# A change to a kernel

A Trainium2 kernel in raw Bass. Each change is traced through the code before it is run; then its result is given, and at the end why.

## The inputs

From the reference program:

~~~python
D_MODEL = 1024
BATCH = 1
SEQ = 128
DEPTH = 2
DEC_BATCH = 1
DEC_SEQ = 128
PAST_LEN = 128
GRID_W = 64
HD = 64
A_HEADS = 8
A_KV_HEADS = 2
A_GROUP = A_HEADS // A_KV_HEADS
WINDOW = 128
BLK = 128
B_HEADS = 4
B_HD = 64
C_HEADS = 8
C_NOPE = 64
C_ROPE = 32
C_V = 64
Q_LORA = 256
KV_LORA = 128
BRANCH_A = A_HEADS * HD
BRANCH_B = B_HEADS * 2 * B_HD
BRANCH_C = C_HEADS * C_V
IN_SPLITS = (A_HEADS * HD, A_KV_HEADS * HD, A_KV_HEADS * HD,
             B_HEADS * 2 * B_HD, B_HEADS * 2 * B_HD, B_HEADS * 2 * B_HD,
             Q_LORA, KV_LORA, C_ROPE, 3 * D_MODEL)
IN_COLS = sum(IN_SPLITS)
N_EXPERTS = 64
TOP_K = 6
N_GROUPS = 8
TOPK_GROUPS = 4
F_EXPERT = 256
F_SHARED = 256
ROUTED_SCALE = 2.5
QBLK = 128
ROPE_BASE = 10000.0
EPS = 1e-6
NEG = -1e30
kernel_name = "hybrid_diffusion_prefix_trunk_step"
~~~

The reference program's inputs, by name, type and shape:

~~~text
x_prompt: float32 [1, 128, 1024]
x_sample: float32 [1, 128, 1024]
cache_swa_k: float32 [1, 2, 128, 2, 64]
cache_swa_v: float32 [1, 2, 128, 2, 64]
cache_dif_k: float32 [1, 2, 128, 4, 2, 64]
cache_dif_v: float32 [1, 2, 128, 4, 128]
cache_mla_ckv: float32 [1, 2, 128, 128]
cache_mla_kpe: float32 [1, 2, 128, 32]
c: float32 [1, 1024]
c_ctx: float32 [1024]
w_mod: float32 [2, 1024, 6144]
b_mod: float32 [2, 6144]
norm_attn_pre: float32 [2, 1024]
norm_attn_post: float32 [2, 1024]
norm_ffn_pre: float32 [2, 1024]
norm_ffn_post: float32 [2, 1024]
w_in: float32 [2, 1024, 5792]
swa_sink: float32 [2, 8]
dif_lq1: float32 [2, 64]
dif_lk1: float32 [2, 64]
dif_lq2: float32 [2, 64]
dif_lk2: float32 [2, 64]
dif_subln: float32 [2, 128]
mla_q_norm: float32 [2, 256]
mla_w_uq: float32 [2, 256, 768]
mla_kv_norm: float32 [2, 128]
mla_w_ukv: float32 [2, 128, 1024]
w_branch_a: float32 [2, 512, 1024]
w_branch_b: float32 [2, 512, 1024]
w_branch_c: float32 [2, 512, 1024]
w_out: float32 [2, 1024, 1024]
router_w: float32 [2, 1024, 64]
router_bias: float32 [2, 64]
moe_w_gate: float32 [2, 64, 1024, 256]
moe_w_up: float32 [2, 64, 1024, 256]
moe_w_down: float32 [2, 64, 256, 1024]
shared_w_gate: float32 [2, 1024, 256]
shared_w_up: float32 [2, 1024, 256]
shared_w_down: float32 [2, 256, 1024]
~~~

## The kernel

This version passes the check below. Parts that the changes do not touch are left out, as marked.

~~~python
import math
from contextlib import ExitStack
import numpy as np
import concourse.bass as bass
from concourse import mybir
from concourse.bass import ds
F32 = mybir.dt.float32
I32 = mybir.dt.int32
U32 = mybir.dt.uint32
ALU = mybir.AluOpType
ACT = mybir.ActivationFunctionType
X = mybir.AxisListType.X
P = 128
D = 1024
KC = D // P
T = 256
# ... lines 17 to 25 left out
N_EXPERTS, N_GROUPS, TOP_K, TOPK_GROUPS, F_EXPERT = 64, 8, 6, 4, 256
ROUTED_SCALE = 2.5
CAP = 64
ROUNDS_OF_8 = CAP // 8
HALF = D // 2
ROW = D + N_EXPERTS
PAIRS = N_EXPERTS // 2
# ... lines 33 to 38 left out
EXPERT_LOADS = 3 * N_EXPERTS
# ... lines 40 to 54 left out
PASS_STEPS = 17
# ... lines 56 to 59 left out
def rope_tables(dim, rows, first):
    half = dim // 4
# ... lines 62 to 64 left out
    cos, sin, swap = np.ones((P, P), np.float32), np.zeros((P, P), np.float32), np.zeros((P, P), np.float32)
# ... lines 66 to 75 left out
CONSTS = ("ident", "ones", "cos_ab", "sin_ab", "swap_ab", "cos_c", "sin_c", "swap_c")
def constants():
    tables = [np.eye(P, dtype=np.float32), np.ones((P, P), np.float32)]
# ... lines 79 to 81 left out
    tables.append(np.tile(np.eye(N_EXPERTS, dtype=np.float32), (2, 1)))
    tables.append(np.triu(np.ones((P, P), np.float32), 1))
# ... lines 84 to 86 left out
def hybrid_layers(nc, a, o):
    with ExitStack() as ctx:
# ... lines 89 to 92 left out
        PS = ctx.enter_context(nc.psum_tensor("PS", [P, 8, 512], F32))
        ring = sb("ring", [P, RING_SLOTS, 2048])
        xr = sb("xr", [P, 2, D])
        const = sb("const", [P, len(CONSTS) * P + T + N_EXPERTS + P + 4])
        cst = {n: const[:, i * P:(i + 1) * P] for i, n in enumerate(CONSTS)}
        tokkey = const[:, len(CONSTS) * P:len(CONSTS) * P + T]
        stack, ahead, tok_column = (const[:, len(CONSTS) * P + T:][:, i:i + n] for i, n in ((0, N_EXPERTS), (N_EXPERTS, P), (N_EXPERTS + P, 4)))
        ident, ones = cst["ident"], cst["ones"]
# ... lines 101 to 110 left out
        rbias = sb("rbias", [P, N_EXPERTS])
# ... lines 112 to 119 left out
        sel = sb("sel", [P, 2, N_EXPERTS])
        gatew = sb("gatew", [P, 2, N_EXPERTS])
        ranks = sb("ranks", [P, 4])
# ... lines 123 to 171 left out
        rw = view(21760, KC, N_EXPERTS)
# ... lines 173 to 186 left out
        keys = view(15808, T)[0:N_EXPERTS]
        lists = view(16064, CAP)[0:N_EXPERTS]
        keyT = view(16128, PAIRS)
        row_i = view(16160, PAIRS).bitcast(U32)
        shid = view(14656, 2, T)
        first_hot = view(8960, 2, P)
# ... lines 193 to 196 left out
        r_score, r_bias = view(8192, 2, N_EXPERTS), view(8320, 2, N_EXPERTS)
# ... lines 198 to 242 left out
        ranks_done, first_hot_ready, first_done, first_rows = (
            sem("ranks_done"), sem("first_hot_ready"), sem("first_done"), sem("first_rows"))
        list_ready, list_tr, rows_ready = sem("list_ready"), sem("list_tr"), sem("rows_ready")
        xg_in = [sem(f"xg_in{i}") for i in range(XG)]
        xe_tr, xe_ready, gu_done, tanh_ready, hid_ready, hid_tr, hidT_ready, down_done, og_ready, hot_ready = (
            sem("xe_tr"), sem("xe_ready"), sem("gu_done"), sem("tanh_ready"), sem("hid_ready"), sem("hid_tr"),
# ... lines 249 to 265 left out
        def apart(engine):
            engine.sem_inc(taken, 1)
        @block.sync
        def _(sp):
            passes = sp.alloc_register("sp_passes")
            sp.reg_mov(passes, 0)
            for l in range(DEPTH):
                rounds = sp.snap(l * ROUNDS + sp.snap(passes, min_val=0, max_val=8) * PASS_ROUNDS)
# ... lines 274 to 297 left out
                def experts_pass(base, q):
# ... lines 299 to 311 left out
                    sp.wait_ge(spare_used, sp.snap(q * 2) + 1)
# ... lines 313 to 315 left out
                before_l = sp.snap(passes, min_val=0, max_val=8)
                experts_pass(rounds + ROUNDS, before_l)
                sp.wait_ge(npass_ready, l + 1)
                apart(sp)
                npass = sp.value_load(npass_i[0:1, 0:1], min_val=1, max_val=4)
                with sp.If(npass > 1):
                    with sp.Fori(1, npass) as p:
                        q = sp.snap(before_l + p)
                        sp.wait_ge(spare_used, sp.snap(q * 2))
# ... lines 325 to 329 left out
        def _(pool):
# ... lines 331 to 337 left out
            apart(pool)
# ... lines 339 to 342 left out
            for l in range(DEPTH):
                pool.wait_ge(params_free, l + 1)
                apart(pool)
# ... lines 346 to 351 left out
                pool.dma_start(rbias[:], at_layer(a["router_bias"], l).broadcast_to([P, N_EXPERTS])).then_inc(params_in, 16)
                pool.dma_start(lamc[:], at_layer(a["lam_consts"], l).broadcast_to([P, 2])).then_inc(params_in, 16)
                pool.wait_ge(x_ready, (l + 1) * 2)
                apart(pool)
# ... lines 356 to 358 left out
                apart(pool)
# ... lines 360 to 370 left out
                apart(pool)
# ... lines 372 to 374 left out
                apart(pool)
# ... lines 376 to 378 left out
                apart(pool)
                pool.dma_start(at_layer(o["dif_k"][0], l).rearrange("o s h m d -> s (o h m d)"), state[:, 0:512]).then_inc(state_out, 16)
                pool.dma_start(at_layer(o["swa_k"][0], l).rearrange("o s h d -> s (o h d)"), state[:, 512:640]).then_inc(state_out, 16)
                pool.dma_start(at_layer(o["ckv"][0], l).rearrange("o s d -> s (o d)"), state[:, 640:768]).then_inc(state_out, 16)
                pool.dma_start(at_layer(o["kpe"][0], l).rearrange("o s d -> s (o d)"), state[:, 768:800]).then_inc(state_out, 16)
                pool.wait_ge(pv_done, l * UNITS + UNITS)
                apart(pool)
                pool.dma_start(rw.rearrange("p k n -> p (k n)"), at_layer(a["w_router"], l).rearrange("o p n -> p (o n)")).then_inc(rw_in, 16)
                def load_post(which):
                    for t in range(2):
                        pool.dma_start(postb[:, t, :], post_rows[which, t:t + 1, :].broadcast_to([P, D])).then_inc(postb_in, 16)
                pool.wait_ge(rows_out, (l + 1) * MOD_BATCH * 16)
                apart(pool)
                load_post(0)
                pool.wait_ge(wout_done, l * 4 + 4)
                apart(pool)
                pool.memset(xg, 0.0).then_inc(xg_set, 1)
                pool.wait_ge(x1_ready, (l + 1) * 2)
                apart(pool)
                load_post(1)
                for t in range(2):
                    pool.wait_ge(htok_ready, l * 4 + 2 * t + 2)
                    apart(pool)
                    pool.dma_start(table[P * t:P * (t + 1), 0:D], h2x[:, t, 0:D]).then_inc(table_in, 16)
                pool.wait_ge(gw_ready, l + 1)
                apart(pool)
                for t in range(2):
                    pool.dma_start(table[P * t:P * (t + 1), D:ROW], h2x[:, t, D:ROW]).then_inc(table_in, 16)
                pool.wait_ge(npass_ready, l + 1)
                apart(pool)
                npass = pool.value_load(npass_i[0:1, 0:1], min_val=1, max_val=4)
                pool.wait_ge(table_in, (l + 1) * 64)
                pool.wait_ge(xg_set, l + 1)
# ... lines 412 to 418 stand in the diff
                            pool.wait_ge(rows_ready, q + 1)
                            apart(pool)
                        if g >= XG:
                            pool.wait_ge(hid_ready, q * N_EXPERTS + 2 * (g - XG + 1))
                            apart(pool)
                        pool.indirect_dma_start(xg[:, g % XG, :], None, table, bass.IndirectOffsetOnAxis(ap=row_i[:, g:g + 1], axis=0),
                                                bounds_check=T - 1, oob_is_err=False).then_inc(xg_in[g % XG], 16)
                pool.reg_add(passes, passes, npass)
            pool.wait_ge(state_out, DEPTH * 6 * 16)
            for t, name in enumerate(("y_prompt", "y_sample")):
                pool.wait_ge(x_ready, DEPTH * 2 + t + 1)
                apart(pool)
                pool.dma_start(o[name][0], xr[:, t, :]).then_inc(y_out, 16)
            pool.wait_ge(y_out, 32)
        @block.tensor
        def _(pe):
            crow = view(2048, D)
            def transpose(out, in_, n=P):
                return pe.transpose(out, in_, ident[0:n, 0:n])
            pe.sem_inc(ring_free, RING_SLOTS)
            pe.wait_ge(consts_in, 16)
            pe.wait_ge(start_in, 32)
            transpose(PS[:, 4, 0:2 * KC], crow[0:2 * KC, 0:P], 2 * KC).then_inc(start_tr, 1)
            pe.wait_ge(cond_ready, 2)
            passes = pe.alloc_register("pe_passes")
            pe.reg_mov(passes, 0)
            for l in range(DEPTH):
                before_l = pe.snap(passes, min_val=0, max_val=8)
                def arrived(n):
                    pe.wait_ge(ring_in[n % RING_SLOTS], (l * ROUNDS + n // RING_SLOTS + 1) * 16)
                def arrived_pair(n, base):
                    count = base + (n // RING_SLOTS + 1)
                    pe.wait_ge(pair_in[n % RING_SLOTS // 2], count * 16)
                def normalised(call, t, src, bank, frees=0):
                    pe.wait_ge(xn_ready, l * 4 + (2 * call + t + 1))
                    for c in range(KC):
                        last = transpose(PS[:, bank + c // 4, (c % 4) * P:(c % 4 + 1) * P], src[:, t, c * P:(c + 1) * P])
                        if c == 0 and frees:
                            release(last, frees)
                        if c % 4 == 3:
                            last.then_inc(xn_tr, 1)
                def release(first, loads=1):
                    first.then_inc(ring_free, loads)
                MOD_BANK = (1, 5, 6)
                def mod_batch(batch, frees=0):
                    group, half = divmod(batch, 2)
                    for g in range(MOD_BATCH):
                        arrived(L_MOD[batch] + g)
                    for k in range(KC):
                        for g in range(MOD_BATCH):
# ... lines 469 to 471 left out
                            if k == 0 and g == 0 and frees:
                                release(last, frees)
                            if k == KC - 1 and (half == 0 or g < 3):
                                release(last)
                    if half:
                        last.then_inc(mod_done, 1)
                def mod_transposes(group, quarters, frees=0):
                    pe.wait_ge(mod_staged, l * 3 + group + 1)
                    for i, q_ in enumerate(quarters):
                        last = transpose(PS[:, MOD_BANK[group], q_ * P:(q_ + 1) * P], mod_rows[:, group, q_ * P:(q_ + 1) * P])
                        if i == 0 and frees:
                            release(last, frees)
# ... lines 484 to 502 left out
                def project(j, n, releases=1, parts=(0, 1)):
# ... lines 504 to 507 left out
                    for m in parts:
                        for k in range(KC):
                            last = pe.matmul(PS[:, j % 2, m * T:(m + 1) * T], w[:, k, m * P:(m + 1) * P], hT[:, k, :],
                                             start=(k == 0), stop=(k == KC - 1))
                            if m == 0 and k == 0 and releases:
                                release(last)
                    if 1 in parts:
                        last.then_inc(z_done, 1)
                for j in range(2):
# ... lines 517 to 519 left out
                    for m in range(2):
                        for k in range(KC):
# ... lines 522 to 528 left out
                            if j == 1 and m == 0 and k == 0:
                                release(last)
# ... lines 531 to 560 left out
                def project_rows(j, n):
# ... lines 562 to 564 left out
                    for t in range(2):
                        for k in range(KC):
                            last = pe.matmul(PS[:, j % 2, t * T:(t + 1) * T], hT[:, k, t * P:(t + 1) * P], w[:, k, :],
                                             start=(k == 0), stop=(k == KC - 1))
                            if t == 0 and k == 0:
                                release(last)
# ... lines 571 to 575 left out
                for k in range(KC):
                    last = pe.matmul(PS[:, 0, 0:T], w_kvk[:, k, 0:P], hT[:, k, :], start=(k == 0), stop=(k == KC - 1))
                    if k == 0:
                        release(last)
# ... lines 580 to 602 left out
                for c in range(2):
                    last = pe.matmul(PS[:, 7, 0:T], ones, sq_lora[:, c, :], start=(c == 0), stop=(c == 1))
# ... lines 605 to 609 left out
                pe.matmul(PS[:, 7, 0:T], ones, sq_lora[:, 2, :], start=True, stop=True).then_inc(ssq_ready, 1)
# ... lines 611 to 615 left out
                for i in range(4):
                    b = prep_bank(7 + i)
                    for h in range(2):
                        for k in range(2):
                            last = pe.matmul(PS[0:C_QK, b, h * T:(h + 1) * T], w[:, k, (2 * i + h) * C_QK:(2 * i + h + 1) * C_QK],
                                             qcn[:, k, :], start=(k == 0), stop=(k == 1))
                            if i == 0 and h == 0 and k == 0:
                                release(last)
# ... lines 624 to 643 left out
                def scores(u):
# ... lines 645 to 652 left out
                    for i in range(n):
# ... lines 654 to 658 left out
                        elif br == "B":
                            j, m = divmod(i, 2)
# ... lines 661 to 703 left out
                def branch_part(j, n):
                    half, jj = divmod(j, 4)
# ... lines 706 to 712 left out
                    for k in range(4):
                        last = pe.matmul(PS[:, b + n // 2, (n % 2) * T:(n % 2 + 1) * T], w[:, k, jj * P:(jj + 1) * P], src[:, k, :],
                                         start=(k == 0), stop=(k == 3))
                        if n == 0 and k == 0 and jj == 0:
                            release(last, 1 if half == 0 else 3)
# ... lines 718 to 748 left out
                for t in range(2):
                    for half in range(2):
                        for k in range(KC):
# ... lines 752 to 758 left out
                            if t == half and k == 0:
                                release(last, 2 if t else 3)
                        last.then_inc(wout_done, 1)
                def tile_ready(t, k):
                    if t == 0 or k < 4:
                        pe.wait_ge(h_act, l * 20 + 8 + 8 * t + k + 1)
                    else:
                        pe.wait_ge(h_dve, l * 12 + 8 + k - 3)
                def router(t):
                    if t:
                        pe.wait_ge(parts_ready, l * 2 + 1)
                    for k in range(KC):
                        tile_ready(t, k)
                        side = (k % 2) * N_EXPERTS
                        last = pe.matmul(PS[side:side + N_EXPERTS, 3, t * P:(t + 1) * P], rw[:, k, :], h2T[:, k, t * P:(t + 1) * P],
                                         start=(k < 2), stop=(k >= KC - 2), skip_group_check=True)
                    last.then_inc(router_done, 1)
                def logits(t):
                    pe.wait_ge(parts_ready, l * 2 + t + 1)
                    pe.matmul(PS[:, 1, t * N_EXPERTS:(t + 1) * N_EXPERTS], partials[:, t, :], stack, start=True, stop=True).then_inc(logits_done, 1)
                def token_rows(t, half):
                    for c in range(4):
                        last = transpose(PS[:, 4 + 2 * t + half, c * P:(c + 1) * P], h2T[:, 4 * half + c, t * P:(t + 1) * P])
                    last.then_inc(htok_tr, 1)
                def shared_gate_up(t, steps=range(KC)):
                    for k in steps:
                        if t == 0 and k % 4 == 0:
                            arrived(L_SH + k // 4)
                        last = pe.matmul(PS[:, 2 + t, :], h2T[:, k, t * P:(t + 1) * P], wide(L_SH + k // 4)[:, k % 4, :],
                                         start=(k == 0), stop=(k == KC - 1))
                        if t == 1 and k == 4:
                            release(last)
                    if k == KC - 1:
                        last.then_inc(shared_gu, 1)
                def shared_transposes(t):
# ... lines 794 to 799 stand in the diff
                        arrived(L_SH + 2)
                    pe.wait_ge(shid_ready, l * 2 + t + 1)
                    pe.wait_ge(htok_ready, l * 4 + 2 * t + 2)
                    for half in range(2):
                        for f in range(2):
                            last = pe.matmul(PS[:, 4 + 2 * t + half, :], shid[:, f, t * P:(t + 1) * P],
                                             down_slot(L_SH + 2)[:, f, half * HALF:(half + 1) * HALF],
                                             start=(f == 0), stop=(f == 1), skip_group_check=True)
                    return last
                normalised(1, 0, xn2, 0, frees=2)
                pe.wait_ge(rw_in, (l + 1) * 16)
                router(0)
                for half in range(2):
                    token_rows(0, half)
                shared_gate_up(0, range(3))
                normalised(1, 1, xn2, 6)
                shared_gate_up(0, range(3, 5))
                logits(0)
                router(1)
                shared_gate_up(0, range(5, 6))
                logits(1)
# ... lines 821 to 829 stand in the diff
                pe.matmul(PS[:, 0, r0 + 2:r0 + 4], ahead, sel[:, 1, 0:2], start=True, stop=False, skip_group_check=True)
                pe.matmul(PS[:, 0, r0 + 2:r0 + 4], ones, sel[:, 0, 0:2], start=False, stop=True, skip_group_check=True).then_inc(ranks_done, 1)
# ... lines 832 to 838 stand in the diff
                pe.wait_ge(npass_ready, l + 1)
                apart(pe)
                npass = pe.value_load(npass_i[0:1, 0:1], min_val=1, max_val=4)
                with pe.Fori(0, npass) as p:
                    q = pe.snap(before_l + p)
                    base = pe.snap(q * PASS_ROUNDS)
                    done = pe.snap(q * N_EXPERTS)
                    pairs = pe.snap(q * PAIRS)
                    pe_gathers = [pe.snap(q * (16 * len(range(i, PAIRS, XG)))) for i in range(XG)]
                    spare_twice = [pe.snap(q * 64 + 32 * i) for i in (1, 2)]
                    spare_once = [pe.snap(q * 32 + 16 * i) for i in (1, 2)]
                    def in_ring(g, part):
                        return 6 * (g - sum(g > s for s in SPARE_PAIRS)) + 2 * part
                    def landed(g, part):
                        if g not in SPARE_PAIRS:
                            arrived_pair(in_ring(g, part), base)
                        else:
                            use = SPARE_PAIRS.index(g)
                            pe.wait_ge(spare_in[part], spare_twice[use] if part == 2 else spare_once[use])
                    def weights_of(g, part, e, k):
                        w = spare[part][e] if g in SPARE_PAIRS else ring[:, in_ring(g, part) % RING_SLOTS + e, :]
                        return w.rearrange("p (k c) -> p k c", k=k)
                    def used(g, last):
                        if g not in SPARE_PAIRS:
                            release(last, 2)
                    def transpose_lists():
                        pe.wait_ge(list_ready, q + 1)
                        apart(pe)
                        for e in range(2):
                            last = pe.matmul(PS[e * CAP:(e + 1) * CAP, 2, 0:PAIRS], lists, ident[0:N_EXPERTS, e:N_EXPERTS:2],
                                             start=True, stop=True)
                        last.then_inc(list_tr, 1)
# ... lines 871 to 878 stand in the diff
                                w = weights_of(g, k // 4, e, 4)
                                last = pe.matmul(PS[e * CAP:(e + 1) * CAP, 0, :], xe[:, k, e * CAP:(e + 1) * CAP], w[:, k % 4, :],
                                                 start=(k == 0), stop=(k == KC - 1), skip_group_check=True)
                                if e == 0 and k == 4:
                                    used(g, last)
                                if e == 0 and k == 0 and g >= 1:
                                    used(g - 1, last)
                                    if g - 1 in SPARE_PAIRS:
                                        last.then_inc(spare_used, 1)
                        last.then_inc(gu_done, 1)
                    def transpose_hidden(g):
                        pe.wait_ge(hid_ready, done + (2 * g + 2))
                        for f in range(2):
                            last = transpose(PS[:, 0, f * P:(f + 1) * P], hid_rows[:, f * P:(f + 1) * P])
                            if f == 0 and g == 0:
                                release(last, 2)
                        last.then_inc(hid_tr, 1)
                    def down(g):
                        landed(g, 2)
                        pe.wait_ge(hidT_ready, pairs + (g + 1))
                        if g >= 1:
                            pe.wait_ge(og_ready, done + 2 * g)
                        for half in range(2):
                            for f in range(2):
                                for e in range(2):
                                    w = weights_of(g, 2, e, 2)
                                    last = pe.matmul(PS[e * CAP:(e + 1) * CAP, 2 + half, :], hid[:, f, e * CAP:(e + 1) * CAP],
                                                     w[:, f, half * HALF:(half + 1) * HALF], start=(f == 0), stop=(f == 1), skip_group_check=True)
                            last.then_inc(down_done, 1)
                    def transpose_inputs(g, half, frees=0):
                        bank = 3 if g == 0 and half else 1
                        if half == 0:
                            pe.wait_ge(xg_in[g % XG], pe_gathers[g % XG] + 16 * (g // XG + 1))
                        if g >= 1:
                            pe.wait_ge(xe_ready, done + (2 * g + half))
                        for c in range(4):
                            last = transpose(PS[:, bank, c * P:(c + 1) * P], xg[:, g % XG, (4 * half + c) * P:(4 * half + c + 1) * P])
                            if c == 0 and frees:
                                used(g - 1, last)
                        last.then_inc(xe_tr, 1)
                    def combine(g, t, frees=0):
                        if t == 0:
                            pe.wait_ge(hot_ready, pairs + (g + 1))
                        for half in range(2):
                            pe.wait_ge(og_ready, done + (2 * g + half + 1))
                            last = pe.matmul(PS[:, 4 + 2 * t + half, :], hot[:, t * P:(t + 1) * P], og[:, half * HALF:(half + 1) * HALF],
                                             start=False, stop=True, skip_group_check=True)
# ... lines 926 to 944 stand in the diff
                        combine(g - 1, 0, frees=0 if more else 2)
                        transpose_hidden(g)
                        if more:
                            transpose_inputs(g + 1, 1)
                        combine(g - 1, 1)
                        down(g)
                    for t in range(2):
                        combine(PAIRS - 1, t, frees=0 if t else 2)
                pe.reg_add(passes, passes, npass)
        @block.scalar
        def _(act):
            def bank(b):
                return PS[:, b, :]
            def halves(b):
                return b.rearrange("p (m t) -> p m t", m=2)
            act.wait_ge(start_tr, 1)
            act.activation(condE[:], PS[:, 4, 0:2 * KC].rearrange("p (t k) -> p k t", t=2), ACT.Exp, scale=-1.0).then_inc(cond_exp, 1)
            passes = act.alloc_register("act_passes")
            act.reg_mov(passes, 0)
            for l in range(DEPTH):
                before_l = act.snap(passes, min_val=0, max_val=8)
                def squares(dst, src):
                    act.activation(dst, src, ACT.Square).then_inc(sq_ready, 1)
                def sum_of_squares(i, src, junk):
                    act.activation(junk, src, ACT.Square, accum_out=sums[:, i:i + 1]).then_inc(sum_done, 1)
                def tile_banks(t):
                    return PS[:, 4 + 2 * t:6 + 2 * t, :].rearrange("p b n -> p (b n)")
                def modulate(call, dst, t, b, scale, shift, n):
                    act.wait_ge(mod_ready, l * 2 + call + 1)
                    for c in range(n):
                        if c % 4 == 0:
                            act.wait_ge(xn_tr, l * 8 + (4 * call + 2 * t + c // 4 + 1))
                        act.activation(dst[:, c, t * P:(t + 1) * P], PS[:, b + c // 4, (c % 4) * P:(c % 4 + 1) * P], ACT.Identity,
                                       scale=scale[:, c, t:t + 1], bias=shift[:, c, t:t + 1]).then_inc(h_act, 1)
                def projected(j):
                    act.wait_ge(z_done, l * Z_JOBS + j + 1)
                    return bank(j % 2)
                for t in range(2):
                    act.wait_ge(x_ready, l * 2 + t + 1)
                    sum_of_squares(t, xr[:, t, :], xn1[:, t, :])
                def stage_mod(group):
                    act.wait_ge(mod_done, l * 3 + group + 1)
# ... lines 987 to 1020 left out
                def exponentiate(u):
# ... lines 1022 to 1029 left out
                    for i in range(n):
                        m, j = divmod(i, n // 2)
# ... lines 1032 to 1084 left out
                take_partials(0)
                residual_sums(1)
                for half in range(2):
                    take_rows(0, half)
                modulate(1, h2T, 1, 6, pre2, modT[:, 24:32, :], 4)
                take_partials(1)
                act.wait_ge(logits_done, l * 2 + 2)
                act.activation(r_score, bank(1)[:, 0:2 * N_EXPERTS].rearrange("p (t e) -> p t e", t=2), ACT.Tanh, scale=0.5).then_inc(route_exp, 1)
                shared_gate(0)
                for half in range(2):
                    take_rows(1, half)
                shared_gate(1)
                take_shared(0)
                take_shared(1)
                act.wait_ge(npass_ready, l + 1)
                apart(act)
                npass = act.value_load(npass_i[0:1, 0:1], min_val=1, max_val=4)
                with act.Fori(0, npass) as p:
                    q = act.snap(before_l + p)
                    done = act.snap(q * N_EXPERTS)
                    pairs = act.snap(q * PAIRS)
                    def take_inputs(g, half):
                        act.wait_ge(xe_tr, done + (2 * g + half + 1))
                        act.activation(xe[:, 4 * half:4 * half + 4, :].rearrange("p k s -> p (k s)"), bank(3 if g == 0 and half else 1), ACT.Copy).then_inc(xe_ready, 1)
                    def half_tanh(g):
                        act.wait_ge(gu_done, pairs + (g + 1))
                        if g >= 1:
                            act.wait_ge(hid_ready, done + 2 * g)
                        act.activation(th, PS[:, 0, 0:2 * P], ACT.Tanh, scale=0.5).then_inc(tanh_ready, 1)
                    def take_out(g, half):
                        act.wait_ge(down_done, done + (2 * g + half + 1))
                        act.activation(og[:, half * HALF:(half + 1) * HALF], bank(2 + half), ACT.Copy).then_inc(og_ready, 1)
# ... lines 1117 to 1126 stand in the diff
                            for half in range(2):
                                take_inputs(g + 1, half)
                        for half in range(2):
                            take_out(g, half)
                for t in range(2):
                    act.wait_ge(comb_done[t], (before_l + npass) * PAIRS)
                    sum_of_squares(6 + t, tile_banks(t), moe_scaled[:, t, :])
                act.reg_add(passes, passes, npass)
        @block.vector
        def _(dve):
            ve = nc.vector
            class Chain:
                def __init__(self, semaphore, base):
                    self.semaphore, self.base, self.n = semaphore, base, 0
                def __call__(self, ins, own=False):
                    self.add(ins)
                    dve.wait_ge(self.semaphore, self.base + self.n)
                    if own:
                        apart(dve)
                def add(self, ins):
                    self.n += 1
                    ins.then_inc(self.semaphore, 1)
            start = Chain(start_step, 0)
            dve.wait_ge(cond_exp, 1)
            start(ve.tensor_scalar(condE[:], condE[:], 1.0, None, ALU.add))
            start(ve.reciprocal(condE[:], condE[:]))
            dve.wait_ge(start_tr, 1)
            ve.memset(condT[:, :, 2:32], 0.0).then_inc(cond_ready, 1)
            ve.tensor_tensor(condT[:, :, 0:2], PS[:, 4, 0:2 * KC].rearrange("p (t k) -> p k t", t=2), condE[:], ALU.mult).then_inc(cond_ready, 1)
            dve.sem_inc(params_free, 1)
            passes = dve.alloc_register("dve_passes")
            dve.reg_mov(passes, 0)
            for l in range(DEPTH):
                before_l = dve.snap(passes, min_val=0, max_val=8)
# ... lines 1161 to 1169 left out
                def inverse_root(var, y, t):
                    step(ve.tensor_scalar(t.bitcast(I32), var.bitcast(I32), 1, None, ALU.arith_shift_right))
                    step(ve.tensor_scalar(y.bitcast(I32), t.bitcast(I32), -1.0, float(0x5F3759DF), ALU.mult, ALU.add))
# ... lines 1173 to 1177 left out
                def row_root(i, eps=EPS):
# ... lines 1179 to 1181 left out
                    step(ve.tensor_scalar(y.bitcast(I32), var.bitcast(I32), -0.5, float(0x5F3759DF), ALU.mult, ALU.add))
# ... lines 1183 to 1191 left out
                def add_normalised(i, t, rows, rows_in, done, eps):
# ... lines 1193 to 1196 left out
                    ve.tensor_tensor(xr[:, t, :], xr[:, t, :], rows[:, t, :], ALU.add).then_inc(done, 1)
# ... lines 1198 to 1386 left out
                both = [P, 2, N_EXPERTS]
                FAR = 3.0e38
                for v in (r_gs[:, :, 8:12], r_mask[:, :, N_EXPERTS:N_EXPERTS + 2]):
# ... lines 1390 to 1396 left out
                dve.wait_ge(vector_step, step.base + step.n)
                tops = r_top.rearrange("p (t g) k -> p t g k", t=2)
                step(ve.tensor_tensor(r_gs[:, :, 0:8], tops[:, :, :, 0], tops[:, :, :, 1], ALU.add), own=True)
                for t in range(2):
                    step.add(ve.max(r_g8[:, t, :], r_gs[:, t, 0:8]))
                dve.wait_ge(vector_step, step.base + step.n)
                step(ve.memset(r_g8[:, :, TOPK_GROUPS:8], -FAR), own=True)
                for t in range(2):
                    step.add(ve.match_replace(out=r_grep[:, t, :], in_to_replace=r_g8[:, t, :], in_values=r_gs[:, t, :], imm_value=FAR))
                dve.wait_ge(vector_step, step.base + step.n)
                step(ve.tensor_scalar(r_gm, r_grep[:, :, 0:8], FAR / 2, 2e30, ALU.is_ge, ALU.mult))
                for t in range(2):
                    grouped = [P, N_GROUPS, 8]
                    step(ve.scalar_tensor_tensor(out=r_mask[:, t, 0:N_EXPERTS].rearrange("p (g k) -> p g k", g=8), in0=per_column(r_gm[:, t, :], grouped, 2),
                                                 scalar=-1e30, in1=r_bias[:, t, :].rearrange("p (g k) -> p g k", g=8), op0=ALU.add, op1=ALU.min), own=True)
                for t in range(2):
                    step.add(ve.max(r_m8[:, t, :], r_mask[:, t, 0:N_EXPERTS]))
                dve.wait_ge(vector_step, step.base + step.n)
                step(ve.memset(r_m8[:, :, TOP_K:8], -FAR), own=True)
                for t in range(2):
                    step.add(ve.match_replace(out=r_mrep[:, t, :], in_to_replace=r_m8[:, t, :], in_values=r_mask[:, t, :], imm_value=FAR))
                dve.wait_ge(vector_step, step.base + step.n)
                ve.tensor_scalar(sel[:], r_mrep[:, :, 0:N_EXPERTS], FAR / 2, None, ALU.is_ge).then_inc(sel_ready, 1)
                dve.wait_ge(sel_ready, l + 1)
                step(ve.tensor_tensor(gatew[:], r_score, sel[:], ALU.mult))
                step(ve.reduce_sum(r_sum, gatew[:], X))
                step(ve.reciprocal(r_sum, r_sum))
                step(ve.tensor_scalar(r_sum, r_sum, 0.5 * ROUTED_SCALE, None, ALU.mult))
                ve.tensor_tensor(h2x[:, :, D:ROW], gatew[:], per_column(r_sum, both, 2), ALU.mult).then_inc(gw_ready, 1)
                shared_hidden(0)
                dve.wait_ge(ranks_done, l + 1)
# ... lines 1428 to 1438 stand in the diff
                npass = dve.value_load(npass_i[0:1, 0:1], min_val=1, max_val=4)
                dve.sem_inc(params_free, 1)
                assert step.n == VECTOR_STEPS, step.n
                with dve.Fori(0, npass) as p:
                    q = dve.snap(before_l + p)
# ... lines 1444 to 1455 stand in the diff
                            pstep(ve.max(eight, keys), own=True)
                        else:
# ... lines 1458 to 1472 stand in the diff
                                                op0=ALU.add, op1=ALU.mult).then_inc(expert_step, 1)
                        dve.wait_ge(expert_step, pairs + (g + 1))
                        for e in range(2):
                            rows = slice(e * CAP, (e + 1) * CAP)
                            ve.scalar_tensor_tensor(out=hid_rows[rows], in0=PS[rows, 0, 2 * P:4 * P],
                                                    scalar=xg[rows, g % XG, D + 2 * g + e:D + 2 * g + e + 1], in1=act_g[rows],
                                                    op0=ALU.mult, op1=ALU.mult).then_inc(hid_ready, 1)
                    def spread(g):
                        if g >= 1:
                            dve.wait_ge(comb_done[1], pairs + g)
                        ve.tensor_scalar(hot, tokkey, keyT[:, g:g + 1], None, ALU.is_equal).then_inc(hot_ready, 1)
# ... lines 1484 to 1493 stand in the diff
                    add_normalised(6 + t, t, moe_scaled, 2, x_ready, EPS)
                assert step.n == TAIL_STEPS, step.n
def rows_by_partition(w):
    rows, n = w.shape[-2:]
    lead = w.shape[:-2]
    v = w.reshape(*lead, rows // P, P, n)
    return np.ascontiguousarray(np.moveaxis(v, -3, -2)).reshape(*lead, P, rows // P * n)
def pack_blocks(w):
    out = np.zeros((DEPTH, LOADS, P, 2048), np.float32)
    for l in range(DEPTH):
        def put(n, matrix):
            packed = rows_by_partition(matrix)
            out[l, n, :, :packed.shape[-1]] = packed
        for batch in range(6):
            for g in range(MOD_BATCH):
                put(L_MOD[batch] + g, w["w_mod"][l][:, 256 * (MOD_BATCH * batch + g):256 * (MOD_BATCH * batch + g + 1)])
        w_in = w["w_in"][l]
        for j in range(2):
            heads = [w_in[:, QA + 256 * (m % 2) + HD * (2 * j + m // 2):][:, :HD] for m in range(4)]
            put(L_QA[j], np.concatenate(heads, axis=1))
        for n, c0 in ((L_KVA, KA), (L_QD[0], QD), (L_QD[1], QD + 256), (L_KD[0], KD), (L_KD[1], KD + 256),
                      (L_VD[0], VD), (L_VD[1], VD + 256), (L_QC, QC)):
            put(n, w_in[:, c0:c0 + 256])
        for j in range(2):
            put(L_GL01 + j, w_in[:, GL + 256 * j:GL + 256 * (j + 1)])
        put(L_UQ, w["mla_w_uq"][l])
        for j in range(10):
            put(L_GL + j, w_in[:, GL + 256 * (j + 2):GL + 256 * (j + 3)])
        for half in range(2):
            for b, name in enumerate(("w_branch_a", "w_branch_b", "w_branch_c")):
                put(L_BR + 3 * half + b, w[name][l][:, 512 * half:512 * half + 512])
# ... lines 1525 to 1537 left out
def pack_experts(w):
    gate_up = np.concatenate([w["moe_w_gate"], w["moe_w_up"]], axis=3)
    gate_up = gate_up.reshape(DEPTH, N_EXPERTS, 2, 4, P, 2 * F_EXPERT).transpose(0, 1, 2, 4, 3, 5).reshape(DEPTH, N_EXPERTS, 2, P, 2048)
    down = rows_by_partition(w["moe_w_down"]).reshape(DEPTH, N_EXPERTS, 1, P, 2048)
    parts = np.concatenate([gate_up, down], axis=2).reshape(DEPTH, PAIRS, 2, 3, P, 2048)
    return np.ascontiguousarray(parts.transpose(0, 1, 3, 4, 2, 5)).reshape(DEPTH, PAIRS, 3, P, 4096)
# ... lines 1544 to 1568 left out
~~~

## The check

Each version is built for the chip and then run in the instruction-level simulator with its race detector on. The run must end, and the outputs must be finite and agree with the reference within bounds. A version can fail by a data race, a semaphore race, a deadlock, NaN or inf, wrong values, a read of memory that it has not written, or a refusal by the build. The simulator fills memory that was never written with NaN and refuses most reads of bytes that still belong to an earlier tile. The race detector takes semaphore waits and drains, with what follows from them, as order. Queue order serves between TensorE's matmuls and transposes, except in the row-tile case below; on another engine it does not order a compute instruction's write after an earlier compute instruction's read, whatever the distance. It also counts as data races, when nothing orders them, two engines on one PSUM bank and 32-partition quadrant, reads included; two matmuls from different row tiles of one tiling mode into one bank and quadrant; and two Pool instructions in which different Q7 cores both read or both write the same 16 partitions, the cores being counted from each operand's start partition. A wait on an engine's compute instruction covers its earlier compute instructions. Most reads of SBUF or PSUM bytes last written under another tensor's name are refused, padding included.

## Change 1, to the kernel above

~~~diff
--- before.py
+++ after.py
@@ -412,7 +412,7 @@
                 apart(pool)
                 with pool.Fori(0, npass) as p:
                     q = pool.snap(pool.snap(passes, min_val=0, max_val=8) + p)
-                    pool.wait_ge(first_rows, q + 1)
+                    pool.wait_ge(first_rows, pool.snap(q + l) + 1)
                     apart(pool)
                     for g in range(PAIRS):
                         if g == 1:
@@ -794,6 +794,8 @@
                     pe.wait_ge(shared_hid, l * 2 + t + 1)
                     for f in range(2):
                         last = transpose(PS[:, 2 + t, f * P:(f + 1) * P], sh_rows[:, t, f * P:(f + 1) * P])
+                        if t == 0 and f == 0:
+                            release(last)
                     last.then_inc(shid_tr, 1)
                 def shared_down(t):
                     if t == 0:
@@ -821,9 +823,9 @@
                 shared_gate_up(0, range(6, KC))
                 for half in range(2):
                     token_rows(1, half)
-                shared_gate_up(1)
+                shared_gate_up(1, range(5))
                 pe.wait_ge(sel_ready, l + 1)
-                release(pe.matmul(PS[:, 0, 0:N_EXPERTS], ones, sel[:, 0, :], start=True, stop=False))
+                pe.matmul(PS[:, 0, 0:N_EXPERTS], ones, sel[:, 0, :], start=True, stop=False)
                 pe.matmul(PS[:, 0, 0:N_EXPERTS], ones, sel[:, 1, :], start=False, stop=True)
                 r0 = N_EXPERTS
                 pe.matmul(PS[:, 0, r0:r0 + 2], ahead, sel[:, 0, 0:2], start=True, stop=True, skip_group_check=True)
@@ -832,7 +834,14 @@
                 for t in range(2):
                     last = transpose(PS[0:N_EXPERTS, 1, P + t * P:P + (t + 1) * P], sel[:, t, :])
                 last.then_inc(keys_tr, 1)
+                shared_gate_up(1, range(5, KC))
+                def first_tokens():
+                    for t in range(2):
+                        last = pe.matmul(PS[:, 1, 0:2], first_hot[:, t, :], tok_column[:, 2 * t:2 * t + 2], start=(t == 0), stop=(t == 1))
+                    last.then_inc(first_done, 1)
                 shared_transposes(0)
+                pe.wait_ge(first_hot_ready, pe.snap(before_l + l) * 4 + 4)
+                first_tokens()
                 shared_down(0)
                 shared_transposes(1)
                 release(shared_down(1))
@@ -871,8 +880,6 @@
                     def gate_up(g):
                         pe.wait_ge(xe_ready, done + (2 * g + 2))
                         for k in range(KC):
-                            if g == 0 and k == 3:
-                                transpose_lists()
                             for e in range(2):
                                 if k % 4 == 0 and e == 0:
                                     landed(g, k // 4)
@@ -926,19 +933,21 @@
                             if half == 0 and frees:
                                 release(last, frees)
                         last.then_inc(comb_done[t], 1)
-                    pe.wait_ge(first_hot_ready, (q + 1) * 4)
-                    for t in range(2):
-                        last = pe.matmul(PS[:, 1, 0:2], first_hot[:, t, :], tok_column[:, 2 * t:2 * t + 2], start=(t == 0), stop=(t == 1))
-                    last.then_inc(first_done, 1)
                     for half in range(2):
                         transpose_inputs(0, half)
+                    transpose_lists()
                     gate_up(0)
                     transpose_hidden(0)
+                    transpose_inputs(1, 0)
                     down(0)
-                    for half in range(2):
-                        transpose_inputs(1, half)
+                    transpose_inputs(1, 1)
+                    uses = pe.snap(q + l)
                     for g in range(1, PAIRS):
                         more = g + 1 < PAIRS
+                        if not more:
+                            pe.wait_ge(xe_ready, done + (2 * g + 2))
+                            pe.wait_ge(first_hot_ready, uses * 4 + 8)
+                            first_tokens()
                         gate_up(g)
                         if more:
                             transpose_inputs(g + 1, 0, frees=2)
@@ -1117,10 +1126,10 @@
                     for half in range(2):
                         take_inputs(0, half)
                     half_tanh(0)
+                    take_inputs(1, 0)
                     for half in range(2):
                         take_out(0, half)
-                    for half in range(2):
-                        take_inputs(1, half)
+                    take_inputs(1, 1)
                     for g in range(1, PAIRS):
                         half_tanh(g)
                         if g + 1 < PAIRS:
@@ -1428,11 +1437,21 @@
                 step(ve.tensor_scalar(ranks[:], PS[:, 0, N_EXPERTS:N_EXPERTS + 4], -1.0, float(T), ALU.mult, ALU.add))
                 dve.wait_ge(keys_tr, l + 1)
                 step(ve.tensor_tensor(keys, PS[0:N_EXPERTS, 1, P:P + T], tokkey[0:N_EXPERTS], ALU.mult))
+                def first_tokens():
+                    for j in range(4):
+                        t, e = divmod(j, 2)
+                        ve.tensor_scalar(first_hot[:, t, e * CAP:(e + 1) * CAP], tokkey[:, 0:CAP], ranks[:, j:j + 1], sel[:, t, e:e + 1],
+                                         ALU.is_equal, ALU.mult).then_inc(first_hot_ready, 1)
+                def first_row(uses):
+                    dve.wait_ge(first_done, uses + 1)
+                    ve.tensor_scalar(row_i[:, 0:1], PS[:, 1, 0:1], -1.0, float(T), ALU.mult, ALU.add).then_inc(first_rows, 1)
+                first_tokens()
                 step(ve.reduce_max(r_most, PS[:, 0, 0:N_EXPERTS], X))
                 step(ve.tensor_scalar(r_np, r_most, CAP + 0.5, 1.0, ALU.is_gt, ALU.add))
                 for k in (2, 3):
                     step(ve.scalar_tensor_tensor(out=r_np, in0=r_most, scalar=k * CAP + 0.5, in1=r_np, op0=ALU.is_gt, op1=ALU.add))
                 ve.tensor_copy(npass_i[:], r_np).then_inc(npass_ready, 1)
+                first_row(dve.snap(before_l + l))
                 shared_hidden(1)
                 dve.wait_ge(npass_ready, l + 1)
                 apart(dve)
@@ -1444,12 +1463,6 @@
                     done = dve.snap(q * N_EXPERTS)
                     pairs = dve.snap(q * PAIRS)
                     pstep = Chain(pass_step, q * PASS_STEPS)
-                    for j in range(4):
-                        t, e = divmod(j, 2)
-                        ve.tensor_scalar(first_hot[:, t, e * CAP:(e + 1) * CAP], tokkey[:, 0:CAP], ranks[:, j:j + 1], sel[:, t, e:e + 1],
-                                         ALU.is_equal, ALU.mult).then_inc(first_hot_ready, 1)
-                    dve.wait_ge(first_hot_ready, (q + 1) * 4)
-                    apart(dve)
                     for r in range(ROUNDS_OF_8):
                         eight = lists[:, 8 * r:8 * r + 8]
                         if r < ROUNDS_OF_8 - 1:
@@ -1458,15 +1471,10 @@
                             ve.max(eight, keys).then_inc(list_ready, 1)
                             dve.wait_ge(list_ready, q + 1)
                             apart(dve)
-                        if r == 0:
-                            dve.wait_ge(first_done, q + 1)
-                            ve.tensor_scalar(row_i[:, 0:1], PS[:, 1, 0:1], -1.0, float(T), ALU.mult, ALU.add).then_inc(first_rows, 1)
                         pstep(ve.match_replace(out=keys, in_to_replace=eight, in_values=keys, imm_value=0.0), own=True)
                     dve.wait_ge(list_tr, q + 1)
                     pstep(ve.tensor_copy(keyT, PS[:, 2, 0:PAIRS]))
                     ve.tensor_scalar(row_i[:, 1:PAIRS], keyT[:, 1:PAIRS], -1.0, float(T), ALU.mult, ALU.add).then_inc(rows_ready, 1)
-                    pstep(ve.tensor_scalar(ranks[:], ranks[:], float(CAP), None, ALU.add))
-                    assert pstep.n == PASS_STEPS, pstep.n
                     def hidden(g):
                         dve.wait_ge(tanh_ready, pairs + (g + 1))
                         ve.scalar_tensor_tensor(out=act_g, in0=th, scalar=1.0, in1=PS[:, 0, 0:2 * P],
@@ -1484,10 +1492,16 @@
                     def copy_hidden(g):
                         dve.wait_ge(hid_tr, pairs + (g + 1))
                         ve.tensor_copy(hid, PS[:, 0, 0:2 * P].rearrange("p (f s) -> p f s", f=2)).then_inc(hidT_ready, 1)
+                    uses = dve.snap(q + l)
                     for g in range(PAIRS):
                         hidden(g)
                         copy_hidden(g)
                         spread(g)
+                        if g == PAIRS - 2:
+                            pstep(ve.tensor_scalar(ranks[:], ranks[:], float(CAP), None, ALU.add))
+                            first_tokens()
+                    first_row(uses + 1)
+                    assert pstep.n == PASS_STEPS, pstep.n
                 dve.reg_add(passes, passes, npass)
                 step = Chain(tail_step, l * TAIL_STEPS)
                 for t in range(2):
~~~

### Trace

1. Hunks in order.
 - Pool: the wait on `first_rows` goes from `q + 1` to `q + l + 1`.
 - PE `shared_transposes`: gains one `release(last)` at t=0, f=0; the release on the `ones` x `sel` matmul goes away.
 - PE prelude: `shared_gate_up(1)` is split into `range(5)` and `range(5, KC)`. New `first_tokens()` reads `first_hot` and writes `PS[:, 1, 0:2]`.
 - PE pass: `transpose_lists()` (bank 2) moves ahead of `gate_up(0)`. `transpose_inputs(1, 0)` (bank 1) moves ahead of `down(0)`. `first_tokens()` runs at g=31 instead of at the head of the pass.
 - ACT: `take_inputs(1, 0)` comes ahead of the two `take_out(0, ...)`.
 - DVE prelude: writes `first_hot`, and reads bank 1 into `row_i[:, 0:1]`.
 - DVE pass: the head block goes. The `ranks` step and `first_tokens()` move to g=30, and `first_row(uses + 1)` goes to the end.

2. Counts of `first_hot_ready`. Layer l contributes 4 in its prelude and each pass contributes 4.
 - In the prelude of layer 0 the PE waits for 0*4+4 = 4, which is right.
 - In pass q=0 it waits for (0+0)*4+8 = 8: 4 from the prelude and 4 from g=30.
 - With one pass in layer 0, layer 1 has `before_l` = 1. Its prelude waits (1+1)*4+4 = 12, and 8+4 = 12. Its pass waits (1+1)*4+8 = 16, also exact.

3. Counts of `first_done` and `first_rows`.
 - Layer 0 prelude: `first_row(0)` waits for 1, and `first_rows` becomes 1. Pool in q=0 waits for 0+0+1 = 1.
 - The end of that pass waits for `first_done` 2 and raises `first_rows` to 2.
 - The layer 1 prelude waits for 3 and raises it to 3. Pool waits for 1+1+1 = 3.
 - With a second pass in layer 0, Pool waits for 2, raised at the end of pass 0.
 The surplus increment of each layer's last pass is accounted for by `+ l`.

4. `PASS_STEPS` = 17: seven `max` steps, eight `match_replace`, one `keyT` copy and one `ranks` step make 17. `step.n` is untouched, because neither new DVE function calls `step`.

5. Ring releases. `shared_gate_up(1, range(5))` reaches k=4 and releases once. The other release now hangs on the first transpose of `shared_transposes(0)`, after k=7 has read the second load. The total and the order hold. `shared_gu` is raised only when k == KC-1, so the first part does not raise it and the second does once.

6. Can the prelude deadlock? The PE runs `shared_transposes(0)`, which needs `shared_hid` from `shared_hidden(0)`. DVE issues that before `ranks_done`. DVE then takes `keys_tr`, which the PE gave before that point, and writes `first_hot`. The PE issues `first_tokens`, and DVE's `first_row` proceeds to `shared_hidden(1)`, whose gate-up finished earlier on the PE. No cycle.

7. Bank 1 in the prelude. The keys at `PS[0:64, 1, P:P+256]` are read by a DVE `step`, which waits for itself before `first_tokens`. The PE waits for `first_hot_ready`, so its write follows that read. The next PE write to bank 1 is `transpose_inputs(0, 0)`. It waits for `xg_in[0]`, whose gather waited for `first_rows`, raised by the DVE read itself. Closed by that chain.

8. Operands of DVE `first_tokens`. In the prelude `ranks` was written by a waiting `step` and `sel` by a waited instruction. In the pass, `pstep(...ranks...)` waits before the reads. The write of `ranks` at g=30 follows the earlier reads, because DVE's `first_done` wait covers the `first_hot` instructions. Whether view 8960 or `row_i` at 16160 shares bytes with something live in the prelude depends on lines left out.

9. Bank 2 for `transpose_lists`. In a first pass, `shared_down` waited for `shid_ready`. In a later one, `combine(31, ...)` waited for `og_ready`. The next write, `down(0)`, waits for `hidT_ready`, which DVE raises after its `keyT` copy.

10. The g=1 prefetch. `transpose_inputs(1, 0)` waits for `xe_ready` >= done+2, so bank 1 is drained. ACT's `take_inputs(1, 0)` waits for `xe_tr` done+3, issued after `gate_up(0)`, so `xe` may be overwritten. `transpose_inputs(1, 1)` waits for done+3, which ACT gives without needing the PE further. A middle trip, g=15, is unchanged.

11. At g=31 the PE waits for `xe_ready` done+64, so ACT has left bank 1. `first_hot_ready` needs DVE past `spread(30)`, which needs `comb_done[1]` >= pairs+30, given by `combine(29, 1)` inside PE trip 30. No cycle. The PE then writes `PS[:, 1, 0:2]`.

12. Who protects the DVE read of that result? DVE runs `hidden(31)`, `copy_hidden(31)`, `spread(31)`, then `first_row(uses + 1)`, reading `PS[:, 1, 0:1]` and raising only `first_rows`. If another pass follows, step 7's chain through Pool covers it. For the last pass of layer 0, no gather follows in that layer.

13. What does the PE do after that pass? `combine(31, t)` waits for `hot_ready` pairs+32 and `og_ready`. `hot_ready` comes from `spread(31)`, the instruction before the `first_row` read, so it does not cover the read. Then come `reg_add` and layer 1. There `MOD_BANK = (1, 5, 6)`, so group 0 of `mod_batch` writes bank 1, and its printed waits are only `arrived(L_MOD[batch] + g)`, i.e. `ring_in`. Those loads come from SP against `ring_free`, which the PE raises, so no DVE instruction after `spread(31)` is in that chain.

14. Could a wait before `mod_batch(0)` save it? The call sites are among the lines left out. Group 0 depends only on `condT` and weights, not on `x_ready`, and its results feed the first modulation. Formerly bank 1's last reader in a pass was ACT's `take_inputs(31, 1)`, covered by `xe_ready`, so no DVE wait was needed for bank 1 there. The new read outlives that cover. The Trainium skill's PSUM page says two engines on the same bank and quadrant collide, and asks for a semaphore guard by bank. No printed line has the PE wait for `first_rows`.

15. Weighing. Counts, releases, operands and progress hold. The fault is the surplus DVE read of bank 1 at the end of layer 0's last pass against layer 1's group 0 modulation matmuls. It is unordered whatever the timing, unless an unseen wait stands before `mod_batch(0)`. Values would probably stay right, since the surplus row index is rewritten in the next prelude. The forecast is a data race on PSUM bank 1.

Verdict before the run: it fails with a data race (chance of passing: 30 in 100).

### Result

The version failed with a data race.

~~~text
PsumBankConflict: PSUM bank conflict (core 0): PE WRITE(PS) and the earlier DVE READ(PS) both use PSUM bank 1, partitions 0-31, and nothing orders them: the earlier instruction is DVE instruction #561 and engine PE is only synchronized with DVE instructions through #560.
Prior Instruction I-11709 : DVE TensorScalarPtr wait:S[first_done]>=R[DVE_tmp_11706] out=[dt.uint32@region_set+16160:[[23936, 128], [1, 1]]] in=[dt.float32@PS_set+512:[[4096, 128], [1, 1]], -1, 256] op0=AluOpType.mult reverse0=False op1=AluOpType.add reverse1=False apply_transpose=False is_tensor_scalar_addr=False is_scalar_tensor_tensor=False is_tensor_tensor_scan=False negate_second_output=False  update:S[first_rows]++1
Current Instruction I-5387 :  PE Matmult wait:S[ring_in3]>=96 out=[dt.float32@PS_set+512:[[4096, 32], [1, 256]]] in=[dt.float32@ring_set:[[24576, 128], [1, 256]], dt.float32@condT_set:[[256, 128], [1, 32]]] start_tensor_calc=True stop_tensor_calc=False tile_size=(128, 32) tile_position=(0, 0) 
~~~

## Trying a fix

Steps 12 to 14 found this fault. DVE #561 is `first_row(uses + 1)`, reading `PS[:, 1, 0:1]`. The later PE matmul, with `condT` and a wait only on `ring_in3` >= 96, is layer 1's modulation; PE knows DVE through #560, likely `spread(31)`. PE needs a `first_rows` wait at the pass end, before the last `combine`.

~~~diff
--- before.py
+++ after.py
@@ -958,4 +958,5 @@
                         combine(g - 1, 1)
                         down(g)
+                    pe.wait_ge(first_rows, uses + 2)
                     for t in range(2):
                         combine(PAIRS - 1, t, frees=0 if t else 2)
~~~

After pass q of layer l, `first_rows` has had l + 1 prelude and q + 1 pass increments, so `uses + 2` is exact and covers the last bank 1 read. DVE needs only `first_done` and `comb_done[1]` from `combine(30, 1)`, both issued before the wait, so no cycle appears. The next increment follows a later `first_done`, so the semaphore stays ordered. Left-out views that share bytes with `first_hot` or `row_i` remain the main risk. Chance of passing: 87 in 100.

The patched version passed the check.

The pass confirms that the wait closes the reported conflict, and the check reports no other fault; the patched version was not run on a chip. It is a cure. "DVE needs only `first_done` and `comb_done[1]`" is false: `hidden(31)` and `copy_hidden(31)` also wait for `tanh_ready` and `hid_tr`, both fed by work issued before the wait. Given up is the overlap of the last two `combine` calls with that read; after them would also serve.

## Why change 1 failed

The message and the Trainium skill's PSUM page give the deciding rule: two engines on one bank and quadrant need an order. The page says an actual overlap raises `PSUM_COLLISION` and can corrupt the read, so a chip is exposed; whether the two would overlap in time there was not tested. Before the change the read stood at the pass head, where `first_rows`, Pool's gather and `xg_in` ordered the next PE write.

The trace in hindsight. The forecast of a data race on bank 1 was right, and by the real cause. Steps 12 and 13 decided it and hold. The counts in steps 2 to 4 recount as printed.

Step 14 rested on left-out call sites; the failing run settles that no wait there covers the read. Step 8's doubt about views that share bytes also rested on left-out lines; the patched version passed with no fault reported there. Step 15's remark that values would probably stay right was not tested.

To carry over. When a PSUM read is moved to the end of a loop as preparation for the next trip, check the last trip: find which wait orders the read before the next write to that bank once the loop, and the consumer that carried the order, is gone.
